# A change to a kernel

A Trainium2 kernel in raw Bass. Each change is traced through the code before it is run; then its result is given, and at the end why.

## The inputs

From the reference program:

~~~python
D_MODEL = 1024
BATCH = 1
SEQ = 1024
DEPTH = 1
HEAD_DIM = 64
SSM_WIDTH = 3 * D_MODEL // 8
FFT_WIDTH = D_MODEL // 4
ATT_WIDTH = D_MODEL - SSM_WIDTH - FFT_WIDTH
SSM_GROUP = 16
SSM_GROUPS = SSM_WIDTH // SSM_GROUP
SSM_STATE = 64
FFT_HEADS = FFT_WIDTH // HEAD_DIM
N_Q_HEADS = ATT_WIDTH // HEAD_DIM
N_KV_HEADS = 2
GQA_GROUP = N_Q_HEADS // N_KV_HEADS
KV_WIDTH = N_KV_HEADS * HEAD_DIM
IN_WIDTH = SSM_WIDTH + FFT_WIDTH + ATT_WIDTH + 2 * KV_WIDTH
WINDOW = 128
BLOCK = 128
KV_SPAN = 3 * BLOCK
D_FF = ((8 * D_MODEL // 3 + 255) // 256) * 256
DT_MIN = 1e-3
DT_MAX = 1e-1
RMS_EPS = 1e-6
NEG_INF = -1e30
N_BRANCHES = 4
BRANCH_WIDTH = D_MODEL // N_BRANCHES
LRU_CONV = 4
LRU_BLOCKS = 8
LRU_BLOCK = BRANCH_WIDTH // LRU_BLOCKS
LRU_C = 8.0
POOL_WINDOWS = (2, 4, 8, 16)
POOL_GROUP = BRANCH_WIDTH // len(POOL_WINDOWS)
HGRN_HEADS = 4
HGRN_DK = BRANCH_WIDTH // HGRN_HEADS
HGRN_DV = BRANCH_WIDTH // HGRN_HEADS
HGRN_CHUNK = 64
SCONV_WIDTH = 3
D_FF_2 = 4 * D_MODEL
def setup_inputs(seed=0):
    out = dict(first_inputs(seed))
    for name, value in second_inputs(seed + 1).items():
        if name != "x":
            out[name + "_2"] = value
    return out
def setup_inputs(seed=0):
    import zlib
    import numpy as np
    out = dict(_drawn_inputs(seed))
    spreads = {}
    factors = {'lam_re': 200.0,
     'conv_b': 8.0,
     'lru_b_a_2': 64.0,
     'lru_b_x_2': 30.236,
     'hgrn_norm_2': 14.111,
     'lam_im': 64.0,
     'log_dt': 45.984,
     'b_re': 45.0,
     'b_im': 46.184,
     'c_re': 44.528,
     'c_im': 43.184,
     'lru_conv_b_2': 4.29,
     'pool_scale_2': 3.91}
    for name, (base, spread) in spreads.items():
        noise = np.random.default_rng([zlib.crc32(name.encode()), seed]).standard_normal(out[name].shape)
        drawn = base * np.exp(spread * noise) if base else spread * noise
        out[name] = jnp.asarray(drawn.astype(out[name].dtype))
    for name, factor in factors.items():
        out[name] = (out[name] * factor).astype(out[name].dtype)
    return out
~~~

## The kernel

This version passes the check below. Parts that the changes do not touch are left out, as marked.

~~~python
import math
from contextlib import ExitStack
import numpy as np
import concourse.bass as bass
from concourse import mybir
F32 = mybir.dt.float32
F32R = mybir.dt.float32r
U8 = mybir.dt.uint8
ALU = mybir.AluOpType
ACT = mybir.ActivationFunctionType
AX = mybir.AxisListType
P = 128
T = 1024
D = 1024
NK = 8
EPS = 1e-6
# ... lines 17 to 22 stand in the diff
PI_LO = 3.1415925
HALF = [slice(0, 512), slice(512, T)]
class Marks:
# ... lines 26 to 30 left out
        self.of = {}
        self.fences = {}
        self.engine = None
# ... lines 34 to 39 left out
        self.engine = engine
# ... lines 41 to 52 left out
    def mark(self, name, *key):
        return self.up(1, name, key)
    def dmark(self, name, *key):
        return self.up(16, name, key)
    def done(self, name, *key):
        if self.known:
            return self.sem(name), self.value[(name, *key)]
        return self.sem(name), 0
    def step(self, name):
        assert self.of.setdefault(name, self.engine) == self.engine, name
        self.count[name] = self.count.get(name, 0) + 1
        return self.sem(name), 1
# ... lines 65 to 72 left out
        self.engine = engine
        self.met = {}
    def wait_ge(self, sem, value):
        if self.met.get(sem.name, 0) < value:
            self.met[sem.name] = value
            self.engine.wait_ge(sem, value)
class Dry:
    def matmul(self, *a, **k):
        return self
    transpose = activation = tensor_tensor = tensor_scalar = scalar_tensor_tensor = tensor_copy = matmul
    tensor_reduce = tensor_tensor_scan = reciprocal = memset = copy_predicated = dma_start = wait_ge = then_inc = matmul
PARAM_COLS = {}
def _cols(names):
    at = 0
# ... lines 87 to 137 left out
        self.t, self.kind, self.i, self.n, self.half, self.bank, self.free = t, kind, i, n, half, bank, free
        self.chunk = self.pos = self.j = 0
EVAC_ON_DVE = ("f1d", "f2d")
class Plan:
    def __init__(self):
        self.seq = []
        self.tiles = []
# ... lines 145 to 151 left out
    def put(self, *step):
        self.seq.append(step)
        self.had.add(step)
    def load(self):
# ... lines 156 to 237 left out
def plan_kernel():
    p = Plan()
    def ada(j, n0):
# ... lines 241 to 247 left out
    def tables():
        p.put("tab_load")
        yield
        for k in range(6):
            p.put("tab", k)
            yield
        for b0 in range(0, NG, GB):
            p.put("tab_v", b0)
            yield
            p.put("tab_w", b0)
            yield
            p.put("tab_vst", b0)
            p.put("tab_k", b0)
            yield
            p.put("tab_wst", b0)
# ... lines 263 to 275 stand in the diff
            yield from g
    def first_norm():
        p.put("x_load")
        g0 = chained(ada(0, 0), ada(1, 8))
# ... lines 280 to 284 left out
        for _ in range(3):
            p.load()
# ... lines 287 to 295 left out
    tab = tables()
# ... lines 297 to 388 left out
        for pr in range(2):
# ... lines 390 to 619 left out
def build(nc, t):
    ctx = ExitStack()
    with ctx:
        def sb(name, shape, dt=F32, c=ctx, side=None):
            return c.enter_context(nc.sbuf_tensor(name, list(shape), dt, side=side))
        PSB = [ctx.enter_context(nc.psum_tensor(f"ps{i}", [P, 512], F32)) for i in range(4)]
        PSS = ctx.enter_context(nc.psum_tensor("pss", [P, 2, 512], F32))
        PSC = [ctx.enter_context(nc.psum_tensor(f"pc{i}", [P, 512], F32)) for i in range(2)]
        par = sb("par", [P, NPAR])
        ident = sb("ident", [P, P])
# ... lines 630 to 632 left out
        r8 = sb("r8", [P, NG])
        halfpi = sb("halfpi", [P, 1])
        A = sb("act", [P, 2, NK, T], F32R)
        wraw = sb("wraw", [P, 3, 1024])
        whl = sb("whl", [P, 3, 2, 1024], F32R)
        rcol = sb("rcol", [P, 4])
        cp = ExitStack()
        new = lambda name, *shape: sb(name, list(shape), c=cp, side="right")
# ... lines 641 to 652 stand in the diff
        X0 = sb("x0", [P, NK, T], c=c0)
        tmp0 = [sb(f"tmp{b}", [P, 512], c=c0) for b in range(4)]
        c0.close()
# ... lines 656 to 674 left out
        new = lambda name, *shape: sb(name, list(shape), c=c2, side="right")
# ... lines 676 to 741 left out
        msk = sb("msk", [P, 8, 128], U8, c=c6)
# ... lines 743 to 756 left out
        def col(name, i=0, n=1):
            at = PARAM_COLS[name][0] + i
# ... lines 759 to 762 left out
        SHIFT = {0: gm(0), 1: gm(3), 2: None, 4: None}
        SRC = {0: X0, 1: Y[1], 2: Y[2], 4: Y[4]}
        TMP = {0: [b[:, :] for b in tmp0], **tmp}
# ... lines 766 to 770 left out
        tiles = plan.tiles
        chunk_of = {"f1d": ffn_chunks(22), "f2d": ffn_chunks(32)}
        last_up = {"f1": 21, "f2": 31}
        S = Marks(lambda name: ctx.enter_context(nc.semaphore(name)))
        done, mark, dmark, step, last = S.done, S.mark, S.dmark, S.step, S.last
# ... lines 776 to 817 left out
        def tensor(pe):
# ... lines 819 to 827 left out
            def mm(i):
# ... lines 829 to 834 left out
                if down:
                    c0, k = chunk_of[g.kind][g.chunk]
                    src, cols, ks = H[g.kind[:2]], [(g.pos * k + e) * 128 for e in range(k)], [c0 + e for e in range(k)]
                else:
                    src, cols, ks = A, [128 * k for k in range(8)], list(range(8))
# ... lines 840 to 865 left out
            def ada(j, k, n, free):
# ... lines 867 to 871 left out
                for i in range(8):
                    if j < 2:
                        m = pe.matmul(PSS[:, j, i:i + 1], ring[:, i * 128:i * 128 + 128], col("c", k),
                                      start=k == 0 and i == 0, stop=k == 7, skip_group_check=True)
                    else:
# ... lines 877 to 882 stand in the diff
                    w.wait_ge(*done("tabA", "ko", b0 - GB))
                for i in range(2):
                    if b0:
# ... lines 886 to 901 stand in the diff
                w.wait_ge(*done("d_lw", b))
                w.wait_ge(*done("d_ul", 7))
# ... lines 904 to 906 left out
                else:
                    w.wait_ge(*done("tabA", "wt", NG - GB, 0))
                    w.wait_ge(*done("tabA", "ko", NG - GB))
                for i in range(2):
                    for g in range(NB):
                        for d in range(2):
                            m = pe.matmul(PSC[i][64 * d:64 * d + 64, g * 128:g * 128 + 128],
# ... lines 914 to 947 left out
            def att_score(u):
# ... lines 949 to 953 left out
                for g in range(2):
                    pr = slice(64 * g, 64 * g + 64)
# ... lines 956 to 1079 left out
            def hg_sc(tl, lv, h):
# ... lines 1081 to 1086 left out
                pr = slice(64 * h, 64 * h + 64)
# ... lines 1088 to 1147 left out
            steps = {"start": start, "mm": mm, "x_sq": x_sq, "x_rstd": x_rstd, "ada": ada, "tab_k": tab_k,
# ... lines 1149 to 1155 left out
        def vector(v):
            S.begin("DVE")
            w = Waits(v)
            def tt(out, a, b, op):
                return v.tensor_tensor(out, a, b, op)
            def ts(out, a, s1, op0, s2=None, op1=None):
                return v.tensor_scalar(out, a, s1, s2, op0, op1) if op1 is not None else v.tensor_scalar(out, a, s1, None, op0)
# ... lines 1163 to 1170 left out
            def ada(j, k, n, free):
# ... lines 1172 to 1178 left out
            def ada_out(j):
                mj, gj = mod[:, 8 * j:8 * j + 8], gmod[:, j, :]
                if j < 2:
                    w.wait_ge(*done("ada", j, 7))
# ... lines 1183 to 1185 left out
                if j in (1, 4):
                    ts(gj, mj, 1.0, ALU.add).then_inc(*step("adaD"))
# ... lines 1188 to 1201 left out
            def apply(s, half):
                rb, src, c, tm, shift = rb_bank(s, half), SRC[s], HALF[half], TMP[s], SHIFT[s]
# ... lines 1204 to 1212 left out
                for j in range(9):
                    if j < 8:
# ... lines 1215 to 1222 left out
                        stt(tm[j % nt], src[:, j, c], PRE[s](j), rb, ALU.mult, ALU.mult).then_inc(*mark("apD", "t", s, half, j))
                    if j:
                        i = j - 1
                        if shift is not None:
                            w.wait_ge(*done("apA", s, half, i))
                            stt(A[:, 1, i, c], tm[i % nt], shift(i), A[:, 0, i, c].bitcast(F32), ALU.add,
                                ALU.subtract).then_inc(*mark("apD", s, half, i))
                        elif i % 2 == 0:
                            w.wait_ge(*done("apA", s, half, i))
                            tt(A[:, 1, i, c], tm[i % nt], A[:, 0, i, c].bitcast(F32), ALU.subtract).then_inc(
# ... lines 1233 to 1239 stand in the diff
            def tab(k):
                if k == 0:
                    w.wait_ge(*done("tabA", "dt"))
                    tt(ar, re, dt, ALU.mult).then_inc(*mark("tabD", "ar"))
                    chain(tt(ai, im, dt, ALU.mult))
                    chain(ts(n_, ai, 1.0 / TWO_PI, ALU.mult, MAGIC, ALU.add))
                    chain(ts(n_, n_, MAGIC, ALU.subtract))
# ... lines 1247 to 1250 left out
                elif k == 1:
                    ts(q1, r_, PI_LO, ALU.min, -PI_LO, ALU.max).then_inc(*mark("tabD", "q1"))
                    w.wait_ge(*done("tabA", "q2"))
# ... lines 1254 to 1265 stand in the diff
                    chain(tt(sn, sn, mag, ALU.mult))
                    chain(tt(q1, re, re, ALU.mult))
                    chain(tt(q2, im, im, ALU.mult))
# ... lines 1269 to 1276 left out
                    chain(tt(q1, q1, q2, ALU.subtract))
                    chain(tt(q1, q1, den, ALU.mult))
                elif k == 3:
                    bc = lambda a: a.unsqueeze(2).broadcast_to([P, NG, 16])
                    bb = [Bt[:, i, :, :] for i in range(2)]
                    s16 = [R[:, 1488 + 384 * i:1872 + 384 * i].rearrange("p (g c) -> p g c", c=16) for i in range(3)]
                    chain(tt(s16[0], bb[0], bc(n_), ALU.mult))
                    chain(tt(s16[1], bb[1], bc(q1), ALU.mult))
                    chain(tt(s16[0], s16[0], s16[1], ALU.subtract))
                    chain(tt(s16[1], bb[0], bc(q1), ALU.mult))
                    chain(tt(s16[2], bb[1], bc(n_), ALU.mult))
# ... lines 1288 to 1316 stand in the diff
                tt(t0, sr, pi, ALU.mult).then_inc(*step("tabD"))
                chain(tt(t1, si, pr, ALU.mult))
                if neg:
                    m = stt(d_im, t0, -1.0, t1, ALU.mult, ALU.subtract)
                else:
                    m = tt(d_im, t0, t1, ALU.add)
                m.then_inc(*mark("tabD", name, b0))
                w.wait_ge(*last("tabD"))
# ... lines 1325 to 1339 stand in the diff
                at = 1536 * b
                ph, co, si = (R[:, at + 512 * i:at + 512 * i + 512].rearrange("p (g k) -> p g k", k=128) for i in range(3))
                if n == 0:
                    for e in range(2):
                        w.wait_ge(*done(f"d_vs{e}", NG - 2 * GB + e * GB))
                    w.wait_ge(*done("d_ws", NG - GB))
                    w.wait_ge(*done("d_ks", NG - 1))
                    w.wait_ge(*done("tab", "ko", NG - GB))
                    w.wait_ge(*done("tabA", "ko", NG - GB))
                if n >= 4:
                    w.wait_ge(*done(f"d_cs{b}", n - 4))
                chain(tt(ph, q1[:, gs].unsqueeze(2).broadcast_to([P, 4, 128]),
# ... lines 1352 to 1361 stand in the diff
                w.wait_ge(*done("tabA", "r8"))
                tables_made()
                if b:
                    w.wait_ge(*done("ssmD", "h2", b - 1))
# ... lines 1366 to 1372 stand in the diff
                x = [PSC[i][:, :].rearrange("p (g k) -> p g k", k=128) for i in range(2)]
                cs_, sn_ = Cb[:, 0, :, :], Cb[:, 1, :, :]
# ... lines 1375 to 1381 left out
                tt(h1, h1, t1, ALU.subtract).then_inc(*mark("ssmD", "h1", b))
            def ssm_scan(b):
                for i in (1, 0):
                    src, dst = (q[:, i, :, :].rearrange("p g k -> p (g k)") for q in (Hb, Mt))
                    w.wait_ge(*(done("ssmD", "h1", b) if i else done("ssmP", "rot", b)))
                    v.tensor_tensor_scan(dst, Rb[:, :, :].rearrange("p g k -> p (g k)"), src, 0.0, ALU.mult,
# ... lines 1388 to 1652 left out
            def hg_st(tl, n):
# ... lines 1654 to 1658 left out
                for h in range(2):
                    pr = c_ = slice(64 * h, 64 * h + 64)
# ... lines 1661 to 1699 left out
            def pool(tl, k):
# ... lines 1701 to 1723 left out
                else:
# ... lines 1725 to 1727 left out
                    tt(s4, s4, x, ALU.subtract).then_inc(*mark("poolD", "d", tl))
                    for half in range(2):
                        w.wait_ge(*done("pool", tl, half))
                        ts(s2[:, HALF[half]], PSC[half][:, :], col("pscale", tl), ALU.mult).then_inc(
# ... lines 1732 to 1746 left out
            def merge(n, half):
# ... lines 1748 to 1756 left out
                if k == 0:
                    tt(M[:, j, c], sgn[:, c], PSC[half][:, :], ALU.mult).then_inc(*mark("mgD", "p", n, half))
                else:
                    tt(sgn[:, c], sgn[:, c], PSC[half][:, :], ALU.mult).then_inc(*mark("mgD", "p", n, half))
                    w.wait_ge(*last("mgD"))
                    tt(M[:, j, c], M[:, j, c], sgn[:, c], ALU.add).then_inc(*mark("mgD", "m", n, half))
            def m_split(half, j):
                if j % 4 != 3:
                    w.wait_ge(*done("msA", half, j))
                    tt(A[:, 1, j, HALF[half]], M[:, j, HALF[half]], A[:, 0, j, HALF[half]].bitcast(F32),
                       ALU.subtract).then_inc(*mark("msD", half, j))
            def fence(k, pe_too):
# ... lines 1769 to 1775 stand in the diff
                     "f1_init": f1_init, "h1_gate": h1_gate, "h1_val": h1_val, "h2": h2, "b2_init": b2_init,
                     "hg_init": hg_init, "hg_f": hg_f, "hg_lv": hg_lv, "hg_sc": hg_sc, "hg_e": hg_e, "hg_st": hg_st,
                     "hg_out": hg_out, "lru": lru, "pool": pool, "sconv": sconv, "merge": merge, "m_split": m_split,
                     "fence": fence}
            for kind, *args in plan.seq:
                if kind in steps:
                    steps[kind](*args)
        def scalar(a):
            S.begin("ACT")
            w = Waits(a)
            def av(out, in_, func, bias=None, scale=1.0, accum=None):
                kw = {"scale": scale}
                if bias is not None:
                    kw["bias"] = bias
                if accum is not None:
                    kw["accum_out"] = accum
                return a.activation(out, in_, func, **kw)
            def start():
                a.dma_start(par[:, :], t["par"]).then_inc(*dmark("d_par"))
                a.dma_start(ident[:, :], t["ident"]).then_inc(*dmark("d_ident"))
# ... lines 1796 to 1817 left out
            def apply(s, half):
                c, tm, shift = HALF[half], TMP[s], SHIFT[s]
# ... lines 1820 to 1884 left out
            def chain(m):
                m.then_inc(*step("tabA"))
                w.wait_ge(*last("tabA"))
            def sincos(co, si, ph, key):
                av(co, ph, ACT.Abs).then_inc(*step("tabA"))
                chain(av(si, ph, ACT.Sin, scale=TURN))
                w.wait_ge(*done("ones", "halfpi"))
                av(co, co, ACT.Sin, bias=halfpi[:, 0:1], scale=-TURN).then_inc(*mark("tabA", *key))
            def tab(k):
                dt, ar, ai, n_, r_, mag, cs, sn, den, q1, q2, psi = (tw[:, i, :] for i in range(12))
                if k == 0:
                    w.wait_ge(*done("d_tab", "dI"))
                    av(dt, sp4[:, 2, :], ACT.Exp).then_inc(*mark("tabA", "dt"))
                elif k == 1:
                    w.wait_ge(*done("tabD", "ar"))
                    av(mag, ar, ACT.Exp).then_inc(*step("tabA"))
                    w.wait_ge(*done("tabD", "q1"))
                    av(sn, q1, ACT.Sin).then_inc(*step("tabA"))
                    av(q2, q1, ACT.Abs).then_inc(*mark("tabA", "q2"))
# ... lines 1904 to 1914 stand in the diff
                Wt = R[:, 4416:5184]
                if b0:
                    w.wait_ge(*done("d_ws", b0 - GB))
                for i in range(2):
                    w.wait_ge(*done("tab", "wt", b0, i))
                    av(Wt[:, i * 384:i * 384 + 384], PSC[i][:, 0:384], ACT.Copy).then_inc(*mark("tabA", "wt", b0, i))
            def tab_ko(b0):
                w.wait_ge(*done("tab", "ko", b0))
                if b0:
                    w.wait_ge(*done("d_ks", b0 - 1))
                for g in range(GB):
                    av(R[32 * g:32 * g + 16, 5184:5424], PSC[1][32 * g:32 * g + 16, 0:240], ACT.Copy).then_inc(
                        *(mark("tabA", "ko", b0) if g == GB - 1 else step("tabA")))
            def tab_cs(n):
                at = 1536 * (n % 4)
                ph, co, si = (R[:, at + 512 * i:at + 512 * i + 512].rearrange("p (g k) -> p g k", k=128) for i in range(3))
                w.wait_ge(*done("tabD", "ph", n))
                sincos(co, si, ph, ("cs", n))
            def ssm_out(b):
                gs = slice(b * NB, b * NB + NB)
                w.wait_ge(*done("ssm", "y", b))
                av(U[:, gs, :], PSC[0][:, :].rearrange("p (g k) -> p g k", k=128), ACT.Copy).then_inc(*mark("ssmA", "y", b))
                w.wait_ge(*last("ssmA"))
                for s in range(1, 8, 2):
                    a.dma_start(y_rows(b, s), U[16 * s:16 * s + 16, gs, :]).then_inc(*dmark("d_ysa", b, s))
# ... lines 1940 to 1943 left out
            def glu(j, half):
# ... lines 1945 to 1950 left out
                av(sg[:, half, :], PSC[half][:, :], ACT.Sigmoid).then_inc(*mark("gluA", "sig", j, half))
            def glu_out(j, half):
# ... lines 1953 to 1955 left out
                av(oh, sg[:, half, :].rearrange("p (t k) -> p t k", k=128), ACT.Copy).then_inc(*mark("gluA", "hi", j, half))
            def att_v():
                for b in range(2):
                    w.wait_ge(*done("att", "v", b))
                    av(vrow[:, 4 * b:4 * b + 4, :], PSB[2 + b][:, :].rearrange("p (n d) -> p n d", d=128),
                       ACT.Copy).then_inc(*mark("attA", "v", b))
            def att_exp(u):
# ... lines 1963 to 1966 left out
                for g in range(2):
                    av(sc[:, g, 0:wd], sc[:, g, 0:wd], ACT.Exp, bias=sm[:, 2 + g:3 + g], accum=sm[:, 6 + g:7 + g]).then_inc(
                        *step("attA"))
                av(sm[:, 8:10], sm[:, 4:6], ACT.Exp).then_inc(*mark("attA", "exp", u))
            def att_t(u, free):
                lo, hi = span(UNITS[u][1])
                for g in range(2):
# ... lines 1974 to 1977 left out
                    av(pts[g][:, 0:hi - lo], PSB[tb][:, 0:hi - lo], ACT.Copy).then_inc(*mark("attA", "pt", u, g))
            def att_out(u):
                i, n = UNITS[u]
                if n % 4 == 3:
# ... lines 1982 to 1984 left out
                    av(A[:, 0, 5 + i, c], PSB[3][:, :], ACT.Copy).then_inc(*mark("attA", "o", i, n // 4))
# ... lines 1986 to 2120 left out
            def gate_ld(n):
                if n < 2:
                    for q in (plan.n_fill - 2, plan.n_fill - 1):
                        w.wait_ge(*done(f"d_gs{q % 2}", q))
                    a.dma_start(sgm[n % 3][:, :], t["gs"][n]).then_inc(*dmark(f"d_gl{n % 3}a", n))
            def m_split(half, j):
# ... lines 2127 to 2129 left out
                av(A[:, 0, j, c], M[:, j, c], ACT.Copy).then_inc(*mark("msA", half, j))
# ... lines 2131 to 2133 left out
            steps = {"start": start, "x_load": x_load, "x_again": x_again, "x_sq": x_sq, "x_rstd": x_rstd, "apply": apply,
# ... lines 2135 to 2144 left out
        def gpsimd(g_):
            S.begin("POOL")
            w = Waits(g_)
            def tt(out, a, b, op):
                return g_.tensor_tensor(out, a, b, op)
            def split(n):
# ... lines 2151 to 2153 left out
                tt(whl[:, s, 1, :], wraw[:, s, :], whl[:, s, 0, :].bitcast(F32), ALU.subtract).then_inc(*mark("lo", n))
            def apply(s, half):
                if SHIFT[s] is None:
                    c, tm = HALF[half], TMP[s]
                    for j in range(1, 8, 2):
                        w.wait_ge(*done("apA", s, half, j))
                        tt(A[:, 1, j, c], tm[j % len(tm)], A[:, 0, j, c].bitcast(F32), ALU.subtract).then_inc(
                            *mark("apP", s, half, j))
            def ada(j, k, n, free):
# ... lines 2163 to 2165 left out
                if n >= 20:
                    w.wait_ge(*done("ada", *ADA_AT[n - 4]))
                elif b < 3:
                    w.wait_ge(*done(f"d_us{b}"))
                else:
                    w.wait_ge(*done("attA", "v", 1))
# ... lines 2172 to 2178 stand in the diff
            def tab_wst(b0):
                w.wait_ge(*done("tabA", "wt", b0, 1))
                g_.dma_start(t["wscr"][:, :, b0:b0 + GB, :], R[:, 4416:5184].rearrange("p (i g n) -> p i g n", i=2, n=128)
                             ).then_inc(*dmark("d_ws", b0))
            def tab_kst(b0):
                w.wait_ge(*done("tabA", "ko", b0))
                for g in range(GB):
                    g_.dma_start(t["kscr"][b0 + g], R[32 * g:32 * g + 16, 5184:5424]).then_inc(*dmark("d_ks", b0 + g))
            def tab_cst(n):
                at = 1536 * (n % 4)
                w.wait_ge(*done("tabA", "cs", n))
                g_.dma_start(t["cscr"][:, :, 4 * n:4 * n + 4, :],
                             R[:, at + 512:at + 1536].rearrange("p (i g k) -> p i g k", i=2, k=128)
# ... lines 2192 to 2202 left out
            def glu_out(j, half):
                oh, ol = (A[:, e, j, :].rearrange("p (k t) -> p t k", t=8)[:, 4 * half:4 * half + 4, :] for e in range(2))
                w.wait_ge(*done("gluA", "hi", j, half))
                tt(ol, sg[:, half, :].rearrange("p (t k) -> p t k", k=128), oh.bitcast(F32), ALU.subtract).then_inc(
# ... lines 2207 to 2213 left out
            def h1_val(i):
                w.wait_ge(*done("hidA", "f1", i))
                tt(H["f1"][:, 1, i % Hn, :], pad[2 * i % 3][:, 1:T + 1], H["f1"][:, 0, i % Hn, :].bitcast(F32),
                   ALU.subtract).then_inc(*mark("hidP", "f1", i))
            def h2(i):
                w.wait_ge(*done("hidA", "f2", i))
                tt(H["f2"][:, 1, i % Hn, :], rl[i % 3][:, :], H["f2"][:, 0, i % Hn, :].bitcast(F32),
                   ALU.subtract).then_inc(*mark("hidP", "f2", i))
            def m_split(half, j):
                if j % 4 == 3:
                    c = HALF[half]
                    w.wait_ge(*done("msA", half, j))
                    tt(A[:, 1, j, c], M[:, j, c], A[:, 0, j, c].bitcast(F32), ALU.subtract).then_inc(*mark("msP", half, j))
# ... lines 2227 to 2229 left out
            steps = {"split": split, "apply": apply, "ada": ada, "tab_vst": tab_vst, "tab_wst": tab_wst, "tab_kst": tab_kst,
# ... lines 2231 to 2235 left out
        def sync(q):
# ... lines 2237 to 2239 left out
            def enter():
                for f in pending:
                    w.wait_ge(*f)
                del pending[:]
            def fence(k, pe_too):
                pending.extend(S.at_fence(k))
            def load(n):
# ... lines 2247 to 2251 left out
            def ada(j, k, n, free):
                if j >= 2:
                    return
                if n >= 4:
                    w.wait_ge(*done("ada", *ADA_AT[n - 4]))
# ... lines 2257 to 2276 stand in the diff
                q.dma_start(alt[:, :], t["alt"]).then_inc(*dmark("d_alt"))
            def u_store(i, t_):
                enter()
                w.wait_ge(*evac_done(t_))
                q.dma_start(t["uscr"][i], uT[:, i, :, :].rearrange("p t k -> p (t k)")).then_inc(*dmark(f"d_us{i}"))
            def load_w(b):
                if b < 6:
                    if b:
                        w.wait_ge(*done("ssm", "x", b - 1))
                    else:
                        w.wait_ge(*done("d_ws", NG - GB))
# ... lines 2288 to 2293 left out
            def load_tv(b):
                if b < 6:
                    if b:
                        w.wait_ge(*done("ssm", "y", b - 1))
                    for s in range(8):
                        src = bass.AP(tensor=t["kscr"].tensor, offset=b * NB * 3840 + (7 - s) * 16,
                                      ap=[[240, 16], [3840, NB], [1, 128]])
                        q.dma_start(Tb[16 * s:16 * s + 16, :, :], src).then_inc(*dmark("d_lt", b, s))
# ... lines 2302 to 2308 stand in the diff
                    w.wait_ge(*done(f"d_vs{e}", NG - 2 * GB + e * GB))
                for n in range(2, 6):
# ... lines 2311 to 2314 left out
                for s in range(8):
                    src = bass.AP(tensor=t["uscr"].tensor, offset=128 * s, ap=[[1024, 16], [16 * 1024, NG], [1, 128]])
                    q.dma_start(U[16 * s:16 * s + 16, :, :], src).then_inc(*dmark("d_ul", s))
# ... lines 2318 to 2320 left out
            def ssm_x(b):
# ... lines 2322 to 2333 left out
            def glu_load():
                w.wait_ge(*done("d_ysa", 5, 7))
                w.wait_ge(*done("d_ysb", 5, 6))
                w.wait_ge(*done("ada", 5, 7))
# ... lines 2338 to 2344 left out
            def fft_load():
                w.wait_ge(*done("att", "o", 23, 1))
                w.wait_ge(*done("attD", "o", 2, 1))
                w.wait_ge(*done("ada", 5, 7))
# ... lines 2349 to 2402 left out
            def gate_st(n, t_):
                w.wait_ge(*evac_done(t_))
                q.dma_start(t["gs"][n], sgt[n % 2][:, :]).then_inc(*dmark(f"d_gs{n % 2}", n))
            def gate_ld(n):
                enter()
                if n >= 2:
# ... lines 2409 to 2412 left out
                    q.dma_start(sgm[n % 3][:, :], t["gs"][n]).then_inc(*dmark(f"d_gl{n % 3}s", n))
            def end():
# ... lines 2415 to 2421 stand in the diff
                     "b2_load": b2_load, "b2_init": b2_init, "hg_init": hg_init, "yb_load": yb_load, "lru": lru,
                     "pool": pool, "sconv": sconv, "gate_st": gate_st, "gate_ld": gate_ld, "fence": fence, "end": end}
            for kind, *args in plan.seq:
                if kind in steps:
                    steps[kind](*args)
# ... lines 2427 to 2454 left out
        per = 8 // k
# ... lines 2456 to 2460 left out
def _constants():
# ... lines 2462 to 2467 left out
    for tp in range(8):
        r = slice(tp * 128, tp * 128 + 128)
# ... lines 2470 to 2472 left out
    m = np.arange(64)
    a64 = (m[:, None] * m[None, :]) % 64 * (2 * np.pi / 64)
    c64 = np.zeros((128, 2, 128))
    for b in range(2):
        q = slice(64 * b, 64 * b + 64)
        c64[q, 0, q] = np.cos(a64) / 256
        c64[q, 1, q] = np.sin(a64) / 256
    out["c64"] = c64.astype(f)
# ... lines 2481 to 2499 stand in the diff
    nz[:, 0] = 0
    out["nz"] = nz
    hm = np.zeros((128, 8, 128), f)
    sidx, tidx = np.arange(128)[:, None], np.arange(128)[None, :]
# ... lines 2504 to 2508 left out
    pos = np.arange(1, 1025, dtype=f)
# ... lines 2510 to 2515 left out
    per = 128 // n
# ... lines 2517 to 2521 left out
def _layout(v):
# ... lines 2523 to 2542 left out
    one = np.ones((64, 64), np.float32)
    bd = np.concatenate([_blocks(v["lru_w_a_2"][0], 32), _blocks(v["lru_w_x_2"][0], 32), _blocks(v["pool_w_2"][0], 64),
                         _blocks(np.stack([one, one]), 64), np.zeros((1, 128, 128), np.float32)])
    a["bd"] = np.ascontiguousarray(bd.transpose(1, 0, 2))
    G, S = 24, 64
    p = np.empty((2, S, 3, G), np.float32)
# ... lines 2549 to 2551 left out
    a["ssm_p"] = p.reshape(128, 3, G)
    b = np.stack([v["b_re"][0], v["b_im"][0]]).transpose(1, 3, 0, 2, 4)
# ... lines 2554 to 2560 stand in the diff
    par = np.empty((128, NPAR), np.float32)
    def put(name, x):
        at, n = PARAM_COLS[name]
        par[:, at:at + n] = x
# ... lines 2565 to 2571 left out
    put("sink", np.array([s[3 * g + i] for i in range(3) for g in range(2)], np.float32)[None, :])
    put("eps", np.float32(EPS))
# ... lines 2574 to 2598 left out
~~~

## The check

Each version is built for the chip and then run in the instruction-level simulator with its race detector on. The run must end, and the outputs must be finite and agree with the reference within bounds. A version can fail by a data race, a semaphore race, a deadlock, NaN or inf, wrong values, a read of memory that it has not written, or a refusal by the build. The simulator fills memory that was never written with NaN and refuses most reads of bytes that still belong to an earlier tile.

## Change 1, to the kernel above

~~~diff
--- before.py
+++ after.py
@@ -17,6 +17,8 @@
 NG = 24
 GB = 3
 NB = 4
+VAT = (768, 1536)
+WAT = (2304, 3072)
 TWO_PI = 2.0 * math.pi
 TURN = 6.283185
 MAGIC = 12582912.0
@@ -263,13 +265,10 @@
             p.put("tab_ko", b0)
             yield
             p.put("tab_kst", b0)
-        p.put("tab_kl")
         for n in range(6):
             p.put("tab_cs", n)
             yield
             p.put("tab_cst", n)
-        p.put("tab_end")
-        yield
         p.had.add("tables")
     def chained(*gens):
         for g in gens:
@@ -641,12 +640,12 @@
         sp4 = new("ssmp", P, 3, NG)
         Bt = new("Bt", P, 2, NG, 16)
         Ct = new("Ct", P, 2, NG, 16)
-        ex = new("exps", P, 31)
-        msk15 = new("mask15", P, 15)
+        ex = new("exps", P, 16)
         kidx = new("kidx", P, 128)
         tw = new("tabw", P, 12, NG)
-        PW = new("pow", P, 2, NG, 31)
-        dI = new("dI", 16, NG, 16)
+        PW = new("pow", P, 2, NG, 16)
+        Cn = new("Cn", P, NG, 16)
+        dI = new("dI", P, NG, 16)
         R = new("tab", P, 6192)
         c0 = ExitStack()
         ring0 = [sb(f"adaw{b}", [P, 1024], c=c0) for b in range(4)]
@@ -877,6 +876,7 @@
                         m = pe.matmul(PSB[1][:, i:i + 1], ring[:, i * 128:i * 128 + 128], col("c", k), start=True, stop=True)
                 m.then_inc(*mark("ada", j, k))
             def tab_k(b0):
+                at = WAT[b0 // GB % 2]
                 w.wait_ge(*done("d_ident"))
                 w.wait_ge(*done("tabD", "w", b0))
                 if b0:
@@ -886,16 +886,25 @@
                         w.wait_ge(*done("tabA", "wt", b0 - GB, i))
                     for g in range(GB):
                         m = pe.transpose(PSC[i][:, g * 128:g * 128 + 128],
-                                         R[:, 2208 + i * 384 + g * 128:2336 + i * 384 + g * 128], ident[:, :])
+                                         R[:, at + i * 384 + g * 128:at + 128 + i * 384 + g * 128], ident[:, :])
                     m.then_inc(*mark("tab", "wt", b0, i))
             def tab_ko(b0):
-                w.wait_ge(*done("tabD", "k", b0))
+                at = VAT[b0 // GB % 2]
+                w.wait_ge(*done("tabD", "v", b0))
+                w.wait_ge(*done("tabD", "cn"))
                 w.wait_ge(*done("tabA", "wt", b0, 1))
+                fw, bw = slice(0, 64), slice(64, 128)
                 for g in range(GB):
                     o = PSC[1][32 * g:32 * g + 16, 0:240]
-                    for i in range(2):
-                        at = 2976 + 720 * i + 240 * g
-                        m = pe.matmul(o, Bt[:, i, b0 + g, :], R[:, at:at + 240], start=i == 0, stop=i == 1)
+                    c = (Ct[:, 0, b0 + g, :], Cn[:, b0 + g, :])
+                    for part in range(3):
+                        for i in range(2):
+                            b, q = Bt[:, i, b0 + g, :], at + 384 * i + 128 * g
+                            oc, l, r = ((o[:, 0:112], b[bw, :], R[bw, q + 16:q + 128]), (o[:, 112:128], b, c[i]),
+                                        (o[:, 128:240], b[fw, :], R[fw, q:q + 112]))[part]
+                            m = pe.matmul(oc, l, r, start=i == 0, stop=i == 1 and part != 1)
+                        if part == 1:
+                            pe.matmul(oc, ident[:, 0:16], dI[:, b0 + g, :], start=False, stop=True)
                 m.then_inc(*mark("tab", "ko", b0))
             def ssm_x(b):
                 b0 = b * NB
@@ -1233,7 +1242,7 @@
                                 *mark("apD", s, half, i))
             re, im, ld = sp4[:, 0, :], sp4[:, 1, :], sp4[:, 2, :]
             dt, ar, ai, n_, r_, mag, cs, sn, den, q1, q2, psi = (tw[:, i, :] for i in range(12))
-            s31 = [R[:, i * 744:i * 744 + 744].rearrange("p (g e) -> p g e", e=31) for i in range(2)]
+            s_pw = [R[:, i * 384:i * 384 + 384].rearrange("p (g e) -> p g e", e=16) for i in range(2)]
             def chain(m):
                 m.then_inc(*step("tabD"))
                 w.wait_ge(*last("tabD"))
@@ -1254,12 +1263,12 @@
                     ts(q2, q2, math.pi / 2, ALU.subtract).then_inc(*mark("tabD", "q2"))
                     chain(ts(psi, r_, 1.0 / TWO_PI, ALU.mult))
                 elif k == 2:
-                    bg = lambda a: a.unsqueeze(2).broadcast_to([P, NG, 31])
-                    be = ex[:, :].unsqueeze(1).broadcast_to([P, NG, 31])
-                    tt(s31[0], bg(ar), be, ALU.mult).then_inc(*mark("tabD", "s31"))
-                    chain(tt(s31[1], bg(psi), be, ALU.mult))
-                    chain(ts(PW[:, 0, :, :], s31[1], MAGIC, ALU.add, MAGIC, ALU.subtract))
-                    tt(s31[1], s31[1], PW[:, 0, :, :], ALU.subtract).then_inc(*mark("tabD", "ph31"))
+                    bg = lambda a: a.unsqueeze(2).broadcast_to([P, NG, 16])
+                    be = ex[:, :].unsqueeze(1).broadcast_to([P, NG, 16])
+                    tt(s_pw[0], bg(ar), be, ALU.mult).then_inc(*mark("tabD", "s_pw"))
+                    chain(tt(s_pw[1], bg(psi), be, ALU.mult))
+                    chain(ts(PW[:, 0, :, :], s_pw[1], MAGIC, ALU.add, MAGIC, ALU.subtract))
+                    tt(s_pw[1], s_pw[1], PW[:, 0, :, :], ALU.subtract).then_inc(*mark("tabD", "ph_pw"))
                     w.wait_ge(*done("tabA", "cs"))
                     chain(tt(cs, cs, mag, ALU.mult))
                     chain(ts(cs, cs, -1.0, ALU.add))
@@ -1288,29 +1297,23 @@
                     chain(tt(bb[1], s16[1], s16[2], ALU.add))
                     chain(v.tensor_copy(bb[0], s16[0]))
                 elif k == 4:
-                    w.wait_ge(*done("tabA", "cos31"))
-                    chain(tt(PW[:, 0, :, :], PW[:, 0, :, :], s31[0], ALU.mult))
-                    chain(tt(PW[:, 1, :, :], PW[:, 1, :, :], s31[0], ALU.mult))
-                    bm = msk15[:, :].unsqueeze(1).broadcast_to([P, NG, 15])
-                    chain(tt(PW[:, 0, :, 0:15], PW[:, 0, :, 0:15], bm, ALU.mult))
-                    chain(tt(PW[:, 1, :, 0:15], PW[:, 1, :, 0:15], bm, ALU.mult))
+                    w.wait_ge(*done("tabA", "cos_pw"))
+                    chain(tt(PW[:, 0, :, :], PW[:, 0, :, :], s_pw[0], ALU.mult))
+                    chain(tt(PW[:, 1, :, :], PW[:, 1, :, :], s_pw[0], ALU.mult))
+                    ts(Cn[:, :, :], Ct[:, 1, :, :], -1.0, ALU.mult).then_inc(*mark("tabD", "cn"))
                     chain(ts(q1, psi, 8.0, ALU.mult))
                     chain(ts(q2, q1, MAGIC, ALU.add))
                     chain(ts(q2, q2, MAGIC, ALU.subtract))
                     chain(tt(q1, q1, q2, ALU.subtract))
-            bigs = {"v": (1440, 8), "w": (2208, 8), "k": (2976, 15)}
-            tm = [R[:, 720 * i:720 * i + 720] for i in range(2)]
+            tm = [R[:, 384 * i:384 * i + 384] for i in range(2)]
             def cmul(src, name, off, b0, neg):
                 gs = slice(b0, b0 + GB)
-                at, nblk = bigs[name]
-                if name == "v" and (b0 // GB) % 2:
-                    at = 5424
-                n = GB * nblk * 16
-                v4 = lambda a: a[:, 0:n].rearrange("p (g e c) -> p g e c", e=nblk, c=16)
+                at = (VAT if name == "v" else WAT)[b0 // GB % 2]
+                v4 = lambda a: a.rearrange("p (g e c) -> p g e c", e=8, c=16)
                 t0, t1 = v4(tm[0]), v4(tm[1])
-                d_re, d_im = v4(R[:, at:at + n]), v4(R[:, at + n:at + 2 * n])
-                pr, pi = (PW[:, i, gs, off:off + nblk].unsqueeze(3).broadcast_to([P, GB, nblk, 16]) for i in range(2))
-                sr, si = (src[:, i, gs, :].unsqueeze(2).broadcast_to([P, GB, nblk, 16]) for i in range(2))
+                d_re, d_im = v4(R[:, at:at + 384]), v4(R[:, at + 384:at + 768])
+                pr, pi = (PW[:, i, gs, off:off + 8].unsqueeze(3).broadcast_to([P, GB, 8, 16]) for i in range(2))
+                sr, si = (src[:, i, gs, :].unsqueeze(2).broadcast_to([P, GB, 8, 16]) for i in range(2))
                 tt(t0, sr, pr, ALU.mult).then_inc(*step("tabD"))
                 chain(tt(t1, si, pi, ALU.mult))
                 chain(tt(d_re, t0, t1, ALU.subtract))
@@ -1325,15 +1328,12 @@
             def tab_v(b0):
                 if b0 >= 2 * GB:
                     w.wait_ge(*done(f"d_vs{b0 // GB % 2}", b0 - 2 * GB))
-                cmul(Ct, "v", 15, b0, True)
+                    w.wait_ge(*done("tab", "ko", b0 - 2 * GB))
+                cmul(Ct, "v", 0, b0, True)
             def tab_w(b0):
-                if b0:
-                    w.wait_ge(*done("tab", "wt", b0 - GB, 1))
-                cmul(Bt, "w", 23, b0, False)
-            def tab_k(b0):
-                if b0:
-                    w.wait_ge(*done("tab", "ko", b0 - GB))
-                cmul(Ct, "k", 0, b0, True)
+                if b0 >= 2 * GB:
+                    w.wait_ge(*done("tab", "wt", b0 - 2 * GB, 1))
+                cmul(Bt, "w", 8, b0, False)
             def tab_cs(n):
                 b = n % 4
                 gs = slice(4 * n, 4 * n + 4)
@@ -1352,10 +1352,6 @@
                          kidx[:, :].unsqueeze(1).broadcast_to([P, 4, 128]), ALU.mult))
                 chain(ts(co, ph, MAGIC, ALU.add, MAGIC, ALU.subtract))
                 tt(ph, ph, co, ALU.subtract).then_inc(*mark("tabD", "ph", n))
-            def tab_end():
-                kb = PW[0:16, 0, :, :].rearrange("p g e -> p (g e)")[:, 0:NG * 16].rearrange("p (g n) -> p g n", n=16)
-                w.wait_ge(*done("d_kl"))
-                tt(kb, kb, dI[:, :, :], ALU.add).then_inc(*mark("tabD", "kb"))
             def ssm_x(b):
                 gs = slice(b * NB, b * NB + NB)
                 w.wait_ge(*done("d_nz"))
@@ -1366,7 +1362,7 @@
                 tt(Rb[:, :, :], nz[:, :].unsqueeze(1).broadcast_to([P, NB, 128]),
                    r8[:, gs].unsqueeze(2).broadcast_to([P, NB, 128]), ALU.mult).then_inc(*mark("ssmD", "rb", b))
             def tables_made():
-                w.wait_ge(*done("d_kl2"))
+                w.wait_ge(*done("d_ks", NG - 1))
                 for e in range(4):
                     w.wait_ge(*done(f"d_cs{e}", 4 + e if e < 2 else e))
             def ssm_rot(b):
@@ -1769,7 +1765,7 @@
                 for f in S.at_fence(k):
                     w.wait_ge(*f)
             steps = {"start": start, "ada": ada, "ada_out": ada_out, "x_rstd": x_rstd, "apply": apply, "tab": tab,
-                     "tab_v": tab_v, "tab_w": tab_w, "tab_k": tab_k, "tab_cs": tab_cs, "tab_end": tab_end, "ssm_x": ssm_x,
+                     "tab_v": tab_v, "tab_w": tab_w, "tab_cs": tab_cs, "ssm_x": ssm_x,
                      "ssm_rot": ssm_rot, "ssm_scan": ssm_scan, "ssm_back": ssm_back, "glu_out": glu_out,
                      "att_score": att_score, "att_norm": att_norm, "att_out": att_out, "fft_w": fft_w, "fft_c": fft_c,
                      "fft_out": fft_out, "nadd": nadd, "r_rstd": r_rstd, "r_add": r_add, "r_rstd2": r_rstd2, "ev": ev,
@@ -1904,11 +1900,11 @@
                     w.wait_ge(*done("tabD", "q2"))
                     av(cs, q2, ACT.Sin, scale=-1.0).then_inc(*mark("tabA", "cs"))
                 elif k == 2:
-                    w.wait_ge(*done("tabD", "s31"))
-                    s31 = [R[:, i * 744:i * 744 + 744].rearrange("p (g e) -> p g e", e=31) for i in range(2)]
-                    av(s31[0], s31[0], ACT.Exp).then_inc(*step("tabA"))
-                    w.wait_ge(*done("tabD", "ph31"))
-                    sincos(PW[:, 0, :, :], PW[:, 1, :, :], s31[1], ("cos31",))
+                    w.wait_ge(*done("tabD", "s_pw"))
+                    s_pw = [R[:, i * 384:i * 384 + 384].rearrange("p (g e) -> p g e", e=16) for i in range(2)]
+                    av(s_pw[0], s_pw[0], ACT.Exp).then_inc(*step("tabA"))
+                    w.wait_ge(*done("tabD", "ph_pw"))
+                    sincos(PW[:, 0, :, :], PW[:, 1, :, :], s_pw[1], ("cos_pw",))
                 elif k == 4:
                     av(r8[:, :], ar, ACT.Exp, scale=8.0).then_inc(*mark("tabA", "r8"))
             def tab_k(b0):
@@ -2172,7 +2168,7 @@
                 g_.dma_start(ring1[b], t["w_ada"][j, k]).then_inc(*dmark(f"d_ap{b}", n))
             def tab_vst(b0):
                 vb = b0 // GB % 2
-                at = 5424 if vb else 1440
+                at = VAT[vb]
                 w.wait_ge(*done("tabD", "v", b0))
                 g_.dma_start(t["vscr"][:, :, b0:b0 + GB, :], R[:, at:at + 768].rearrange("p (i g n) -> p i g n", i=2, n=128)
                              ).then_inc(*dmark(f"d_vs{vb}", b0))
@@ -2257,20 +2253,9 @@
                 q.dma_start(ring0[n % 4][:, :], t["w_ada"][j, k]).then_inc(*dmark(f"d_as{n % 4}", n))
             def tab_load():
                 for name, dst, src in (("sp4", sp4, "ssm_p"), ("Bt", Bt, "ssm_b"), ("Ct", Ct, "ssm_c"), ("ex", ex, "exps"),
-                                       ("msk15", msk15, "mask15"), ("kidx", kidx, "kidx"), ("dI", dI, "dI")):
+                                       ("kidx", kidx, "kidx"), ("dI", dI, "dI")):
                     full = tuple(slice(None) for _ in dst.shape)
                     q.dma_start(dst[full], t[src]).then_inc(*dmark("d_tab", name))
-            kb = PW[0:16, 0, :, :].rearrange("p g e -> p (g e)")[:, 0:NG * 16].rearrange("p (g n) -> p g n", n=16)
-            kdiag = t["kscr"][:, :, 112:128].rearrange("g c n -> c g n")
-            def tab_kl():
-                enter()
-                w.wait_ge(*done("d_ks", NG - 1))
-                w.wait_ge(*done("tabD", "k", NG - GB))
-                q.dma_start(kb, kdiag).then_inc(*dmark("d_kl"))
-            def tab_end():
-                enter()
-                w.wait_ge(*done("tabD", "kb"))
-                q.dma_start(kdiag, kb).then_inc(*dmark("d_kl2"))
             def mix_load():
                 enter()
                 q.dma_start(dist[:, :], t["dist"]).then_inc(*dmark("d_dist"))
@@ -2302,7 +2287,7 @@
                     q.dma_start(Vb, t["vscr"][:, :, b * NB:b * NB + NB, :]).then_inc(*dmark("d_lv", b))
             def ssm_load():
                 enter()
-                w.wait_ge(*done("d_kl2"))
+                w.wait_ge(*done("d_ks", NG - 1))
                 w.wait_ge(*done("tab", "ko", NG - GB))
                 w.wait_ge(*done("tabA", "ko", NG - GB))
                 for e in range(2):
@@ -2415,7 +2400,7 @@
                 for name, n in S.count.items():
                     if S.of[name] in ("SP", "ACT", "POOL") and name.startswith("d_"):
                         w.wait_ge(S.sem(name), n)
-            steps = {"load": load, "ada": ada, "tab_load": tab_load, "tab_kl": tab_kl, "tab_end": tab_end,
+            steps = {"load": load, "ada": ada, "tab_load": tab_load,
                      "mix_load": mix_load, "u_store": u_store, "ssm_load": ssm_load, "ssm_x": ssm_x, "ssm_back": ssm_back,
                      "ssm_y": ssm_y, "ssm_out": ssm_out, "glu_w": glu_w, "glu_load": glu_load, "fft_load": fft_load,
                      "fft_s": fft_s, "x_again": x_again, "x_store": x_store, "r_store": r_store, "wb_load": wb_load,
@@ -2481,19 +2466,13 @@
     dist = np.abs(np.arange(128)[:, None] + 128 - np.arange(384)[None, :]).astype(f)
     out["dist"] = np.where(dist <= 128, -dist, f(-1e30)).astype(f)
     out["alt"] = (1 - 2 * (np.arange(128) % 2)).astype(f)[:, None]
-    ex = np.zeros((128, 31), f)
-    msk = np.zeros((128, 15), f)
-    j = np.arange(15)
-    ex[:64, 0:15] = np.maximum(j - 7, 0)
-    ex[64:, 0:15] = np.maximum(7 - j, 0)
-    msk[:64] = j >= 7
-    msk[64:] = j <= 7
+    ex = np.zeros((128, 16), f)
     e = np.arange(8)
-    ex[:64, 15:23] = e + 1
-    ex[64:, 15:23] = 8 - e
-    ex[:64, 23:31] = 7 - e
-    ex[64:, 23:31] = e
-    out["exps"], out["mask15"] = ex, msk
+    ex[:64, 0:8] = e + 1
+    ex[64:, 0:8] = 8 - e
+    ex[:64, 8:16] = 7 - e
+    ex[64:, 8:16] = e
+    out["exps"] = ex
     k = np.arange(128, dtype=f)
     out["kidx"] = np.tile(k, (128, 1))
     nz = np.ones((128, 128), f)
@@ -2554,7 +2533,7 @@
     a["ssm_b"] = np.ascontiguousarray(b).reshape(128, 2, G, 16)
     c = np.stack([v["c_re"][0], v["c_im"][0]]).transpose(3, 0, 1, 2)
     a["ssm_c"] = np.ascontiguousarray(np.concatenate([c, c]))
-    dI = np.zeros((16, G, 16), np.float32)
+    dI = np.zeros((128, G, 16), np.float32)
     i16 = np.arange(16)
     dI[i16, :, i16] = v["d_skip"][0].reshape(G, 16).T
     a["dI"] = dI
~~~

### Trace

1. Hunks in order.
- Constants: adds `VAT = (768, 1536)` and `WAT = (2304, 3072)`.
- Plan: drops `tab_kl` and `tab_end`.
- SBUF: `ex` goes 31→16 wide, `msk15` goes, `PW` is [P,2,24,16], `Cn` [P,24,16] is new, `dI` has 128 partitions.
- PE: `tab_k` reads W at `WAT`. `tab_ko` builds 240 columns of `PSC[1]` from V, `Ct`, `Cn` and `dI` in three parts.
- DVE: `s31` becomes `s_pw`, the masks go, `Cn` is written, `cmul` is fixed at 8 blocks, the waits of `tab_v` and `tab_w` change, `tab_k` and `tab_end` go, and `tables_made` waits on `d_ks`.
- ACT: renamed keys. POOL: `tab_vst` address. SP: two steps go, and `ssm_load` waits on `d_ks`.
- Host: `exps` has 16 columns, `mask15` goes, `dI` is zero-padded to 128 rows.

2. Space. Old `ex`+`msk15`+`PW` is 124+60+5952 = 6136 bytes per partition. New `ex`+`PW`+`Cn` is 64+3072+1536 = 4672. `dI` stays at 1536, because a 16-row tensor also reserves its bytes on every partition. The total falls by 1464 bytes.

3. Map of `R` (6192 columns): `tm` 0–768, V 768–1536 and 1536–2304, W 2304–3072 and 3072–3840, `Wt` 4416–5184, ko 5184–5424. These are disjoint. `s_pw` takes 0–768 and `s16` takes 1488–2640. Could `s16` meet `s_pw` while ACT still reads it at k=2/3? No, the ranges are apart. The first `tm` write follows `w.wait_ge(*done("tabA", "cos_pw"))`, which counts after the Exp on `s_pw[0]` as well. V and W overlap `s16`, but those uses are chained on the same engine.

4. Do the powers match? The old block j of 15 needed: backward power 7-j for j<7, both halves at power 0 for j=7, forward power j-7 for j>7. New V is `e + 1` forward and `8 - e` backward. Part 0 puts blocks e=1..7 of `bw` in columns 0:112: powers 7..1, as j=0..6 needs. Part 2 puts e=0..6 of `fw` in 128:240: powers 1..7, as j=8..14 needs. Part 1 sums all 128 partitions at power 0 from `Ct[:, 0]` and `Cn`. The imaginary V is `-t0 - t1`, and `Cn` is -Im C, so both signs agree with Re(BC). W uses `off` 8, matching `ex[:, 8:16]`.

5. The skip term. Formerly `kb` added `dI` to `kscr[:, :, 112:128]`. Now `pe.matmul(oc, ident[:, 0:16], dI[:, b0 + g, :], start=False, stop=True)` gives rows 0–15 of `dI`, a diagonal in 16×16, on columns 112:128. Rows 16–127 are zeros from the host and meet zeros of `ident`. All 128 rows are loaded by the DMA, so no unwritten row is read.

6. Do the several starts in one bank destroy sums? For g=0 the quadrant is 0–31. Part 0: start, then add and stop. Part 1's start clears the bits of the whole bank in that quadrant but, as the Trainium skill's PSUM page says, not the data; part 0 is finished by then. Part 1: start, add, add `dI`, stop. Part 2: start, add. No group is open when another starts. g=1 and g=2 sit in quadrants 32–63 and 64–95. All 240 columns are covered: 112+16+112. The mark is on `m`, the last part-2 matmul of g=2, and matmuls complete in program order.

7. Row tiles: part 0 works on rows 64–127 and part 2 on 0–63. Can both write one bank × quadrant at once, which the skill's PSUM page names as a collision? Within a group, three full-height matmuls lie between; they share rows 64–127 with part 0 and rows 0–63 with part 2, so neither small tile can run beside the other. From part 2 of g to part 0 of g+1 the rows do differ, with nothing between, but the outputs are in quadrants g and g+1. The measured collision is for one bank × quadrant; AWS's wording forbids different row tiles in one bank more broadly, yet allows different column tiles there, and these two are both. This stays the residual doubt.

8. Operand starts: lhsT `b[bw, :]` and rhs `R[bw, ...]` both start at 64; outputs start at 32g. All are fp32, with at most 112 columns moving. The operands fit the array's 32-row positions.

9. Producers for PE. `Cn` is marked `cn` in k=4, before any V. `Bt`'s final values are chained in k=3, before V. `Ct` and `dI` come by DMA: ACT waits on `done("d_tab", "dI")`, the last of six loads, 96 in all, so every load has landed. DVE then waits on `tabA dt`, and PE waits on `tabD v`. `ident` is waited for in `tab_k`, earlier on PE.

10. Buffer reuse. b0=0 writes V0/W0 and b0=3 V1/W1 with no wait; both are fresh. b0=6 writes V0 after `d_vs0` for 0 (16) and `tab ko 0`, hence after both readers, and W0 after `tab wt 0, 1`, the later transpose. The last, b0=21, waits on `d_vs1` and ko for 15. Is there a cycle? ko(0) needs V(0), `cn` and ACT's `wt`(0), none of which needs V(6). `PSC[1]`: ko waits for ACT's `wt` copy, and the next transposes wait for `done("tabA", "ko", b0 - GB)`.

11. Removed waits. `tab_kl` carried `d_ks` 23 and `tabD k`; `tab_end` carried `kb`, then `d_kl2`. `ssm_load` and `tables_made` now wait on `done("d_ks", NG - 1)`, 24×16 = 384, meaning every K store landed; that count also follows ACT ko and PE ko, so reads of `Bt`, `Ct`, `Cn`, `dI` and V are over. `kscr` is no longer rewritten, so the two-DMA correction leaves no gap. `tab_cs(0)` still waits on stores of 18 and 21, on `d_ws`, on `d_ks` and on ko before overwriting `R`.

12. Could another SP step have leaned on the removed waits, `mix_load` for one? Its place in the plan and the address of `dist` are among left-out lines; it still calls `enter()`. No printed line shows a dependence.

13. Weighing. Indexing, signs, coverage, reuse and stores close. The riskiest new access is the half-height matmuls into `PSC[1]`; the full-height part 1 between them and the quadrant step `o = PSC[1][32 * g:32 * g + 16, 0:240]` close it. A bank-wide check on row tiles, or an unseen user of the dropped waits, would show as a data race. The forecast is that the version passes.

Verdict before the run: it passes the check (chance of passing: 80 in 100).

### Result

The version failed with a data race.

~~~text
PsumBankConflict: PSUM bank conflict (core 0): PE WRITE(pc1) and the earlier PE WRITE(pc1) both use PSUM bank 7, partitions 0-31, and nothing orders them: the earlier instruction is PE instruction #90 and engine PE is only synchronized with PE instructions through #78. PSUM collision: two Tensor Engine matmuls from different row tiles (stationary operands at SBUF partitions 64 and 0, tiling mode 64x32) write the same PSUM bank quadrant (partitions 0-15 and 0-15) without ordering. The PE array runs different row tiles of one tiling mode concurrently; on trn2 this is NRT error 1004 (PSUM_COLLISION) at 4 or more fp32 columns per matmul and silently wrong sums at 1-2 columns.
Prior Instruction I-166 :  PE Matmult out=[dt.float32@pc1_set:[[512, 16], [1, 112]]] in=[dt.float32@tab_set+397456:[[6192, 64], [1, 112]], dt.float32@Bt_set+49536:[[768, 64], [1, 16]]] start_tensor_calc=False stop_tensor_calc=True tile_size=(64, 32) tile_position=(64, 0) 
Current Instruction I-170 :  PE Matmult out=[dt.float32@pc1_set+128:[[512, 16], [1, 112]]] in=[dt.float32@tab_set+768:[[6192, 64], [1, 112]], dt.float32@Bt_set:[[768, 64], [1, 16]]] start_tensor_calc=True stop_tensor_calc=False tile_size=(64, 32) tile_position=(0, 0) 
~~~

## Trying a fix

The message names two PE writes to `pc1`, bank 7, partitions 0-31. The earlier, I-166 (PE #90), is part 0 with `i == 1`: stationary `b[bw, :]` at partition 64, columns 0:112. The current one, I-170, is part 2 with `i == 0`: `b[fw, :]` at partition 0, columns 128:240. Both are 64x32 tiles. I-167 to I-169 are the full-height matmuls of part 1, which step 7 took for a separator; the check does not take them as order, and PE is synchronized through #78 alone. The new `oc, l, r` table with its half-height slices set this off. A repair must make PE wait for part 0 before part 2 in each group. An increment on the `dI` matmul and a wait on it stand exactly between them and keep the new arithmetic. No other printed place pairs row tiles so.

~~~diff
--- before.py
+++ after.py
@@ -905,5 +905,6 @@
                             m = pe.matmul(oc, l, r, start=i == 0, stop=i == 1 and part != 1)
                         if part == 1:
-                            pe.matmul(oc, ident[:, 0:16], dI[:, b0 + g, :], start=False, stop=True)
+                            pe.matmul(oc, ident[:, 0:16], dI[:, b0 + g, :], start=False, stop=True).then_inc(*step("tab"))
+                            w.wait_ge(*last("tab"))
                 m.then_inc(*mark("tab", "ko", b0))
             def ssm_x(b):
~~~

Matmuls complete in program order, so the `dI` matmul's increment covers part 0, and part 2 starts after the wait. `tab` is already PE's semaphore; each block adds three counts, which `mark` and `done` should absorb as they do for `tabA` and `tabD`. Part 2 of one group and part 0 of the next remain unordered but lie in different quadrants. A bank-wide rule there, or a later fault hidden by this stop, is the remaining risk. Chance of passing: 84 in 100.

The patched version passed the check.

The patched version passed, so ordering part 0 before part 2 within each group was enough for the check; it was not run on a chip. The patch cures the fault that the check reports and keeps the change whole. The bodies of `up` and `last` stand in left-out lines, so that the new wait covers the `dI` matmul is read from how these helpers are used elsewhere and from the run. It gives up any overlap of part 2 with the matmuls before it in its group. "A repair must make PE wait" is too strong: `PSC[0]` for one half's products, with ACT's copies changed to match, would also keep the row tiles apart.

## Why change 1 failed

The deciding rule comes from the message, and the Trainium skill's PSUM page agrees: two TensorE writes from different row tiles of one tiling mode into one bank × quadrant raise the collision. Disjoint columns do not help. Before the change each matmul of `tab_ko` had all 128 partitions as contraction rows, so no two row tiles met in `PSC[1]`.

The hazard is real on trn2. Whether three full-height matmuls between the two keep them apart on a chip is settled by neither the rule nor the code, so harm from this pair is unclear (not run).

The trace in hindsight. Step 7 went wrong. It named the right pair, then closed it with "they share rows 64–127 with part 0 and rows 0–63 with part 2, so neither small tile can run beside the other". That full-height matmuls serialise the tiles around them was inferred from shared rows. The PSUM page leaves synchronization between row tiles to software, and the failing version has no wait from part 0 to part 2. Applying "one bank × quadrant" to `o[:, 0:112]` and `o[:, 128:240]` at g=0 would have shown the fault. The skill's TensorE page does say matmuls start and end in program order, but it also shows row tiles overlapping, so queue order could not close the step.

Step 7 put its residual doubt on part 2 of g against part 0 of g+1, where the quadrants differ; the failing pair lies inside one g. The patched version leaves those neighbours as they were, and it passed. Step 13 repeated the faulty closure.

To carry over. When a change splits matmuls by contraction rows, list each output's bank and 32-partition quadrant by row tile. Two row tiles of one tiling mode in the same bank × quadrant need a semaphore wait or an explicit drain between them, or outputs in separate banks or quadrants; disjoint columns or a full-height matmul between them should not be taken as ordering.
